# A change to a kernel

A Trainium2 kernel in raw Bass. Each change is traced through the code before it is run; then its result is given, and at the end why.

## The inputs

From the reference program:

~~~python
D_MODEL = 1024
BATCH = 1
SEQ = 1024
DEPTH = 1
DEC_BATCH = 8
DEC_SEQ = 8
PAST_LEN = 8192
PAGE_SIZE = 128
CONV_DIM = D_MODEL // 2
CONV_W = 3
GLA_HEADS = 4
GLA_DK = D_MODEL // 2
GLA_DV = D_MODEL
GLA_HEAD_K = GLA_DK // GLA_HEADS
GLA_HEAD_V = GLA_DV // GLA_HEADS
GLA_GATE_RANK = 16
GLA_GATE_TAU = 16.0
GLA_CHUNK = 16
PEER_HEADS = 8
PEER_NKEYS = 128
PEER_EXPERTS = PEER_NKEYS * PEER_NKEYS
PEER_QDIM = 256
PEER_HALF = PEER_QDIM // 2
PEER_TOPK = 16
PEER_BLOCK = 128
N_MOD = 6
EPS = 1e-6
IN_SIZES = (CONV_DIM, CONV_DIM, CONV_DIM, GLA_DK, GLA_DK, GLA_DV, GLA_DV, D_MODEL, D_MODEL, GLA_GATE_RANK)
W_IN_COLS = sum(IN_SIZES)
kernel_name = "hybrid_conv_gla_peer_decoder_step"
_drawn_inputs = setup_inputs
def setup_inputs(seed: int = 0) -> dict:
    key = jax.random.key(seed)
    ks = jax.random.split(key, 26)
    def nrm(k, shape, scale):
        return jax.random.normal(k, shape, jnp.float32) * scale
    def gain(k, width):
        return 1.0 + nrm(k, (DEPTH, width), 0.05)
    return {
        'x_prompt': nrm(ks[0], (BATCH, SEQ, D_MODEL), 1.0),
        'x_sample': nrm(ks[1], (DEC_BATCH, DEC_SEQ, D_MODEL), 1.0),
        'c_prompt': nrm(ks[2], (BATCH, D_MODEL), 1.0),
        'c_sample': nrm(ks[3], (DEC_BATCH, D_MODEL), 1.0),
        'state_conv': nrm(ks[4], (DEPTH, DEC_BATCH, CONV_W - 1, CONV_DIM), 1.0),
        'state_gla': nrm(ks[5], (DEPTH, DEC_BATCH, GLA_HEADS, GLA_HEAD_K, GLA_HEAD_V), 1.0),
        'norm_mix_pre': gain(ks[6], D_MODEL),
        'norm_mix_post': gain(ks[7], D_MODEL),
        'norm_ffn_pre': gain(ks[8], D_MODEL),
        'norm_ffn_post': gain(ks[9], D_MODEL),
        'w_ada': nrm(ks[10], (DEPTH, D_MODEL, N_MOD * D_MODEL), 0.5 * D_MODEL ** -0.5),
        'b_ada': nrm(ks[11], (DEPTH, N_MOD * D_MODEL), 0.02),
        'w_in': nrm(ks[12], (DEPTH, D_MODEL, W_IN_COLS), D_MODEL ** -0.5),
        'conv_w': nrm(ks[13], (DEPTH, CONV_W, CONV_DIM), CONV_W ** -0.5),
        'conv_b': nrm(ks[14], (DEPTH, CONV_DIM), 0.02),
        'w_alpha': nrm(ks[15], (DEPTH, GLA_GATE_RANK, GLA_DK), GLA_GATE_RANK ** -0.5),
        'b_alpha': nrm(ks[16], (DEPTH, GLA_DK), 0.1),
        'gla_norm_w': gain(ks[17], GLA_DV),
        'w_proj_a': nrm(ks[18], (DEPTH, CONV_DIM, D_MODEL), CONV_DIM ** -0.5),
        'w_proj_b': nrm(ks[19], (DEPTH, GLA_DV, D_MODEL), GLA_DV ** -0.5),
        'w_out': nrm(ks[20], (DEPTH, D_MODEL, D_MODEL), D_MODEL ** -0.5),
        'peer_wq': nrm(ks[21], (DEPTH, D_MODEL, PEER_HEADS * PEER_QDIM), D_MODEL ** -0.5),
        'peer_subkeys': nrm(ks[22], (DEPTH, PEER_HEADS, 2, PEER_NKEYS, PEER_HALF), PEER_HALF ** -0.5),
        'peer_u': nrm(ks[23], (DEPTH, PEER_EXPERTS, D_MODEL), D_MODEL ** -0.5),
        'peer_v': nrm(ks[24], (DEPTH, PEER_EXPERTS, D_MODEL), PEER_HEADS ** -0.5),
    }
def setup_inputs(seed=0):
    import zlib
    import numpy as np
    out = dict(_drawn_inputs(seed))
    spreads = {}
    factors = {'norm_ffn_post': 3.907, 'conv_b': 2.772}
    for name, (base, spread) in spreads.items():
        noise = np.random.default_rng([zlib.crc32(name.encode()), seed]).standard_normal(out[name].shape)
        drawn = base * np.exp(spread * noise) if base else spread * noise
        out[name] = __import__('jax').numpy.asarray(drawn.astype(out[name].dtype))
    for name, factor in factors.items():
        out[name] = (out[name] * factor).astype(out[name].dtype)
    return out
~~~

## The kernel

This version passes the check below. Parts that the changes do not touch are left out, as marked.

~~~python
import numpy as np
import concourse.bass as bass
from concourse import mybir
from concourse.alu_op_type import AluOpType as ALU
from contextlib import ExitStack
F32 = mybir.dt.float32
F32R = mybir.dt.float32r
BF16 = mybir.dt.bfloat16
U32 = mybir.dt.uint32
ACT = mybir.ActivationFunctionType
AX = mybir.AxisListType
P = 128
D = 1024
KD = D // P
SEQ = 1024
NSEQ, LSEQ = 8, 8
T = SEQ + NSEQ * LSEQ
NC = 1 + NSEQ
NT = -(-T // P)
TAIL = T - (NT - 1) * P
NST = NT - 1 + NSEQ
# ... lines 22 to 24 left out
H, DK, DV = 4, 128, 256
RANK = 16
TAU = 16.0
LV = 7
PH, NK, TOPK = 8, 128, 16
# ... lines 30 to 51 left out
def chunk_masks():
    sums = np.zeros((2, LV + 2, P, P), np.float32)
    pairs = np.zeros((2, LV + 1, P, P), np.float32)
    j, i = np.arange(P)[:, None], np.arange(P)[None, :]
    for kind, (n, size) in enumerate([(P, P), (TAIL, LSEQ)]):
# ... lines 57 to 65 left out
        sums[kind, LV] = ok & (j >= start) & (j <= i)
        sums[kind, LV + 1] = ok & (j > i) & (j < start + size)
        pairs[kind, LV] = ok & (i == j)
# ... lines 69 to 80 left out
    def sb(self, name, shape, dt=F32):
        return self.tensors.enter_context(self.nc.sbuf_tensor(f"{self.name}_{name}", shape, dt))
# ... lines 83 to 89 left out
def project3(nc, banks, w_hi, w_lo, rhs_hi, rhs_lo, nk):
    for bank, (t0, n) in zip(banks, TB):
        for k in range(nk):
            hi, lo = rhs_hi[:, k, t0:t0 + n], rhs_lo[:, k, t0:t0 + n]
# ... lines 94 to 97 left out
def split(nc, pool, hi, lo, raw, high, low, count):
    nc.gpsimd.tensor_copy(hi, raw).then_inc(high, 1)
    pool.wait_ge(high, count)
    nc.gpsimd.tensor_tensor(lo, raw, hi.bitcast(F32), ALU.subtract).then_inc(low, 1)
# ... lines 102 to 115 left out
def norm_roots(nc, act, s, banks, root, eps, width=D, base=0):
    for bank, (t0, n) in zip(banks, TB):
        nc.scalar.activation(root[:, t0:t0 + n], bank[:, 0:n], ACT.Ln, bias=eps[:, 0:1],
                             scale=1.0 / width).then_inc(s["logged"], 1)
    act.wait_ge(s["logged"], base + len(TB))
    nc.scalar.activation(root[:, :], root[:, :], ACT.Exp, scale=-0.5).then_inc(s["rooted"], 1)
def norm_sems(sc, tag=""):
    return {n: sc.sem(tag + n) for n in ("squared", "summed", "logged", "rooted")}
def modulate(nc, step, out, src, rstd, tmp, gain, shift, done):
    for k in range(KD):
# ... lines 126 to 133 left out
        nc.vector.tensor_tensor(otail, tail, per_sequence(shift[:, k, 1:NC]), ALU.add).then_inc(done, 1)
def residual(nc, step, x, m, rstd, tmp, gain, done):
    for k in range(KD):
# ... lines 137 to 141 left out
        step(nc.vector.scalar_tensor_tensor(out=x[:, k, 0:SEQ], in0=tmp[:, 0:SEQ], scalar=gain[:, k, 0:1],
                                            in1=x[:, k, 0:SEQ], op0=ALU.mult, op1=ALU.add))
        nc.vector.tensor_tensor(x[:, k, SEQ:T], x[:, k, SEQ:T], tmp[:, SEQ:T], ALU.add).then_inc(done, 1)
def condition_phase(nc, A, G):
    with Scope(nc, "cond") as sc:
        WN = 512
        NL = 6 * D // WN
        NBUF = 3
# ... lines 150 to 161 left out
        small_in, x_in, w_in = sc.sem("small_in"), sc.sem("x_in"), [sc.sem(f"w_in{b}") for b in range(NBUF)]
        sig, silu, w_used, r_out, t_mm, mod_out, own, ready, done, high, low = (sc.sem(n) for n in (
            "sig silu w_used r_out t_mm mod_out own ready done high low").split())
        ns = norm_sems(sc)
        PS = G["PS"]
# ... lines 167 to 169 left out
        def _(sp):
            for dst, src in ((c, A["cond"]), (bias, A["ada_bias"]), (gains, A["gains"])):
                sp.dma_start(dst[:], src).then_inc(small_in, 16)
# ... lines 173 to 190 left out
        def _(act):
            act.wait_ge(small_in, 48)
            nc.scalar.activation(sc_c[:], c[:], ACT.Sigmoid).then_inc(sig, 1)
            for n in range(NL):
                act.wait_ge(w_used, n + 1)
                if n >= 2:
                    act.wait_ge(t_mm, n - 1)
                nc.scalar.activation(rows_mod[:, n % 2, :], PS[0:NC, n % 2, 0:WN], ACT.Copy).then_inc(r_out, 1)
# ... lines 199 to 203 left out
            for k in range(KD):
                act.wait_ge(done, k + 1)
                nc.scalar.activation(h_hi[:, k, :], x[:, k, :], ACT.Copy).then_inc(high, 1)
        @block.tensor
        def _(pe):
            pe.wait_ge(ready, 6)
            pe.wait_ge(silu, 1)
            def transposes(n):
# ... lines 212 to 217 left out
                last.then_inc(t_mm, 1)
# ... lines 219 to 231 left out
        def _(dve):
            step = Steps(dve, own)
            dve.wait_ge(sig, 1)
            nc.vector.tensor_tensor(sc_c[:], sc_c[:], c[:], ALU.mult).then_inc(silu, 1)
            dve.wait_ge(small_in, 48)
            for n in range(NL):
                dve.wait_ge(t_mm, n + 1)
                nc.vector.tensor_tensor(mod[:, n * NF:(n + 1) * NF, :],
                                        PS[:, 2 + n % 2, 0:NF * NC].rearrange("p (b c) -> p b c", c=NC),
                                        bias[:, n * NF:(n + 1) * NF][:, :, None].broadcast_to([P, NF, NC]),
                                        ALU.add).then_inc(mod_out, 1)
            dve.wait_ge(mod_out, NL)
            for n, (shift, scale, gate) in enumerate(((0, 1, 2), (3, 4, 5))):
                seg = lambda q: mod[:, q * KD:(q + 1) * KD, :]
                g = lambda q: gains[:, q, :][:, :, None].broadcast_to([P, KD, NC])
                step(nc.vector.scalar_tensor_tensor(out=G["gain"][:, n], in0=seg(scale), scalar=1.0, in1=g(2 * n),
                                                    op0=ALU.add, op1=ALU.mult))
                step(nc.vector.tensor_tensor(G["gate"][:, n], seg(gate), g(2 * n + 1), ALU.mult))
                step(nc.vector.tensor_copy(G["shift"][:, n], seg(shift)))
            dve.wait_ge(ns["rooted"], 1)
            modulate(nc, step, x, x, root, tmp, G["gain"][:, 0], G["shift"][:, 0], done)
            for k in range(KD):
                dve.wait_ge(high, k + 1)
                nc.vector.tensor_tensor(h_lo[:, k, :], x[:, k, :], h_hi[:, k, :].bitcast(F32), ALU.subtract)
def heads_phase(nc, A, G):
    with Scope(nc, "gla") as sc:
        NW = 6
        NSLOT = 4
        SLOT = (0, 1, 2, 3, 0, 1)
# ... lines 261 to 287 stand in the diff
        sg = v[:].rearrange("p t e -> p (t e)")[:, 0:2 * T].rearrange("p (e t) -> p e t", e=2)
        flat = soft[:].rearrange("p t d -> p (t d)")[:, 0:T]
# ... lines 290 to 296 stand in the diff
        bank = lambda b: PS[:, b]
        tiles = [(t, rows(t), 0 if t < NT - 1 else 1) for t in range(NT)]
        assert NT % 2
        @block.sync
        def _(sp):
# ... lines 302 to 309 stand in the diff
                sp.dma_start(w[:, b % 2], A["w_heads"][i, b]).then_inc(w_in[b % 2], 16)
            for b in range(2):
                bring(0, b)
# ... lines 313 to 319 stand in the diff
                sp.dma_start(A["out_gla_s"][i], Ss[:]).then_inc(M["st_saved"], 16)
                sp.wait_ge(M["st_saved"], 32 * (i + 1))
                sp.sem_inc(M["st_free"], 1)
                sp.wait_ge(M["normed"], 2 * (i + 1))
                sp.dma_start(A["ob"][i], o[:]).then_inc(M["ob_saved"], 16)
            with sp.Fori(1, H) as i:
# ... lines 326 to 338 stand in the diff
        def _(pool):
            pool.wait_ge(M["small_in"], 128)
            split(nc, pool, lw_hi[:], lw_lo[:], w_low[:], M["lw_high"], M["lw_low"], 1)
            with pool.Fori(0, H) as i:
                for b in range(NW):
# ... lines 344 to 351 left out
                    split(nc, pool, w_hi[:, SLOT[b]], w_lo[:, SLOT[b]], w[:, b % 2], M["high"], M["low_part"], NW * i + b + 1)
        @block.tensor
        def _(pe):
# ... lines 355 to 357 left out
            for b, (t0, n) in enumerate(TB):
                for kk in range(KD):
                    hi, lo = h_hi[:, kk, t0:t0 + n], h_lo[:, kk, t0:t0 + n]
# ... lines 361 to 365 left out
            with pe.Fori(0, H) as i:
# ... lines 367 to 370 left out
                pe.wait_ge(M["rooted"], i + 1)
# ... lines 372 to 381 left out
                for t, n, _ in tiles:
                    if t >= 3:
                        pe.wait_ge(M["v_out"], NT * i + t - 2)
                    out = PS[0:n, 3 + t % 3, 0:DV]
                    for kk in range(KD):
                        hi, lo = h_hi[:, kk, t * P:t * P + n], h_lo[:, kk, t * P:t * P + n]
                        nc.tensor.matmul(out, hi, w_hi[:, 2:4, kk, :], start=(kk == 0), stop=False)
                        nc.tensor.matmul(out, hi, w_lo[:, 2:4, kk, :], start=False, stop=False)
                        last = nc.tensor.matmul(out, lo, w_hi[:, 2:4, kk, :], start=False, stop=(kk == KD - 1))
                    last.then_inc(M["v_mm"], 1)
                pe.wait_ge(M["z_abs"], 2 * i + 2)
                for b in range(2):
                    pe.wait_ge(M["low_part"], NW * i + 5 + b)
                    if b:
                        pe.wait_ge(M["v_out"], NT * i + NT)
                    for last in project3(nc, [bank(3 * b), bank(3 * b + 1), bank(3 * b + 2)], w_hi[:, b], w_lo[:, b],
# ... lines 398 to 461 stand in the diff
                    for e, src in enumerate((q, k)):
                        last = nc.tensor.matmul(PS[:, 3 + b, 0:n], G["ones"][:, :], src[:, t0:t0 + n],
                                                start=(e == 0), stop=(e == 1))
                last.then_inc(M["sums"], 1)
# ... lines 466 to 471 stand in the diff
                    nc.scalar.activation(q[:, t0:t0 + n], PS[:, b, 0:n], ACT.Copy,
                                         scale=float(DK) ** -0.5).then_inc(M["q_out"], 1)
                steps = Steps(act, M["act_own"], 4 * i)
                act.wait_ge(M["z_min"], 2 * i + 2)
                full = PS[:, 0:2, :].rearrange("p b (t d) -> p (b t) d", d=DK)
                nc.scalar.activation(soft[:, 0:NT - 1, :], full, ACT.Abs).then_inc(M["z_abs"], 1)
                nc.scalar.activation(soft[0:TAIL, NT - 1, :], PS[0:TAIL, 2, 0:DK], ACT.Abs).then_inc(M["z_abs"], 1)
                act.wait_ge(M["z_abs"], 2 * i + 2)
                for part in (soft[:, 0:NT - 1, :], soft[0:TAIL, NT - 1, :]):
                    steps(nc.scalar.activation(part, part, ACT.Exp, scale=-1.0))
                for n, part in ((P, soft[:, 0:NT - 1, :]), (TAIL, soft[0:TAIL, NT - 1, :])):
                    steps(nc.scalar.activation(part, part, ACT.Ln, bias=G["one"][0:n, 0:1]))
# ... lines 484 to 489 stand in the diff
                    nc.scalar.activation(r[:, b // 3, t0:t0 + n], PS[:, b, 0:n], ACT.Copy).then_inc(M["r_out"], 1)
# ... lines 491 to 514 stand in the diff
                act.wait_ge(M["sums"], i + 1)
                norm_roots(nc, act, {"logged": M["logged"], "rooted": M["rooted"]}, [bank(3), bank(4), bank(5)], flat,
                           G["eps"], DV, 3 * i)
                act.wait_ge(M["st_mm"], NST * (i + 1))
                nc.scalar.activation(sg, r[:], ACT.Sigmoid).then_inc(M["r_sig"], 1)
        @block.vector
        def _(dve):
            dve.wait_ge(M["small_in"], 128)
            nc.vector.memset(low[:, :], 1.0).then_inc(M["own"], 1)
            dve.wait_ge(M["own"], 1)
            dve.wait_ge(M["low_mm"], 1)
# ... lines 526 to 532 stand in the diff
                    dve.wait_ge(M["k_mm"], 3 * i + 1 + b)
# ... lines 534 to 593 stand in the diff
                dve.wait_ge(M["r_sig"], i + 1)
                for e in range(2):
                    step(nc.vector.tensor_tensor(r[:, e, :], r[:, e, :], sg[:, e, :], ALU.mult))
                    nc.vector.scalar_tensor_tensor(out=o[:, e, :], in0=o[:, e, :], scalar=gnorm[:, bass.ds(2 * i + e, 1)],
                                                   in1=r[:, e, :], op0=ALU.mult, op1=ALU.mult).then_inc(M["normed"], 1)
                assert step.n == OWN
class Weights:
    def __init__(self, sc, blocks, used, sources):
        self.n, self.used, self.sources = blocks, used, sources
        self.raw = sc.sb("w", [P, blocks, KD, P])
        self.hi, self.lo = sc.sb("w_hi", [P, blocks, KD, P], F32R), sc.sb("w_lo", [P, blocks, KD, P], F32R)
        self.high, self.low, self.passed = sc.sem("w_high"), sc.sem("w_low"), sc.sem("w_passed")
        self.landed = [sc.sem(f"w_in{b}") for b in range(blocks)]
    def bring(self, sp, steps):
        def step(i, later=True):
            for b, src in enumerate(self.sources):
                if later:
                    sp.wait_ge(self.low, self.n * (i - 1) + b + 1)
                nk = src(0).shape[1]
                sp.dma_start(self.raw[:, b, 0:nk], src(i)).then_inc(self.landed[b], 16)
        step(0, later=False)
        with sp.Fori(1, steps) as i:
            step(i)
    def split(self, nc, pool, steps):
        def step(i, later=True):
            for b, src in enumerate(self.sources):
                nk = src(0).shape[1]
                pool.wait_ge(self.landed[b], 16 * i + 16)
                if later:
                    sem, first, more = self.used(b)
                    pool.wait_ge(sem, more * (i - 1) + first)
                pool.sem_inc(self.passed, 1)
                split(nc, pool, self.hi[:, b, 0:nk], self.lo[:, b, 0:nk], self.raw[:, b, 0:nk], self.high, self.low,
                      self.n * i + b + 1)
        step(0, later=False)
        with pool.Fori(1, steps) as i:
            step(i)
# ... lines 631 to 633 left out
def split_inputs(nc, sc, tag, hi, lo, raw, source, chunks):
# ... lines 635 to 641 left out
    def highs(act):
        for k in range(chunks):
            act.wait_ge(landed[k % 2], 16 * (k // 2) + 16)
            nc.scalar.activation(hi[:, k, :], raw[:, k % 2, :], ACT.Copy).then_inc(high, 1)
    def lows(dve):
        for k in range(chunks):
            dve.wait_ge(high, k + 1)
            nc.vector.tensor_tensor(lo[:, k, :], raw[:, k % 2, :], hi[:, k, :].bitcast(F32), ALU.subtract).then_inc(low, 1)
    return fetch, highs, lows, low
def conv_phase(nc, A, G):
    with Scope(nc, "conv") as sc:
        NB = 6
        PS = G["PS"]
# ... lines 655 to 661 left out
        small_in, c_mm, h_mm, b_mm, c_out, u_out, b_out, conv_out, own, saved = (sc.sem(n) for n in (
# ... lines 663 to 668 left out
        def _(sp):
            for dst, src in ((taps, A["conv_w"]), (cbias, A["conv_b"]), (past, A["conv_state"])):
                sp.dma_start(dst[:], src).then_inc(small_in, 16)
# ... lines 672 to 681 left out
        def _(pe):
            with pe.Fori(0, CC // 2) as i:
                for n in range(NB):
                    c, kind = n // 3, n % 3
# ... lines 686 to 691 left out
                    for last in w.project(nc, pe, 2 * i + c, kind, sets(n), G["h_hi"], G["h_lo"]):
                        last.then_inc((c_mm, h_mm, b_mm)[kind], 1)
        @block.scalar
        def _(act):
            act.sem_inc(b_out, 3)
            with act.Fori(0, CC // 2) as i:
                for n in (0, 2, 3, 5):
# ... lines 699 to 704 left out
                    for b, (t0, m) in enumerate(TB):
                        act.wait_ge(mm, 6 * i + 3 * c + b + 1)
                        nc.scalar.activation(dst[:, t0:t0 + m], sets(n)[b][:, 0:m], ACT.Copy).then_inc(out, 1)
        @block.vector
        def _(dve):
            dve.sem_inc(u_out, 3)
            dve.sem_inc(conv_out, 1)
            dve.wait_ge(small_in, 48)
            step = Steps(dve, own)
            step(nc.vector.memset(up[:, 0:CW - 1], 0.0))
            with dve.Fori(0, CC // 2) as i:
                step = Steps(dve, own, 2 * OPS * i + 1)
                for c in range(2):
# ... lines 718 to 742 left out
                    nc.vector.tensor_tensor(a_in[:, ch].rearrange("p a t -> p (a t)"), y[:, :], bg[:, :],
                                            ALU.mult).then_inc(conv_out, 1)
                    dve.wait_ge(conv_out, 2 * i + c + 2)
                    assert step.n == OPS * (c + 1)
def gate_phase(nc, A, G):
    with Scope(nc, "side") as sc:
        PS = G["PS"]
        sig = sc.sb("sig", [P, 2, 2, T])
        mm, out, free = (sc.sem(n) for n in "mm out free".split())
# ... lines 752 to 788 left out
def merge_phase(nc, A, G):
    with Scope(nc, "merge") as sc:
        PS, merged = G["PS"], G["merged"]
# ... lines 792 to 795 left out
        parts = sc.sb("parts", [P, 2, T])
        mm, part, done = (sc.sem(n) for n in "mm part done".split())
# ... lines 798 to 826 left out
        def _(dve):
            dve.sem_inc(part, 6)
            lows(dve)
            with dve.Fori(0, KD) as i:
                dve.wait_ge(sig_in, 16 * i + 16)
                for n in range(2):
                    for b, (t0, m) in enumerate(TB):
                        dve.wait_ge(mm, 6 * i + 3 * n + b + 1)
                        nc.vector.tensor_tensor(parts[:, n, t0:t0 + m], sets(n)[b][:, 0:m], sig[:, n, t0:t0 + m],
                                                ALU.mult).then_inc(part, 1)
# ... lines 837 to 849 left out
        PS, merged = G["PS"], G["merged"]
# ... lines 851 to 926 left out
def keys_phase(nc, A, G):
    with Scope(nc, "keys") as sc:
        NB = 2
        PS = G["PS"]
# ... lines 931 to 941 left out
        sub_in, q_mm, q_out, s_mm, s_out, own, listed, passed, high, low, h_high, h_low, q_free, passed_pool = (sc.sem(n) for n in (
# ... lines 943 to 1034 left out
class Hidden:
    def __init__(self, sc, A, G, slots, banks, first):
        self.A, self.G, self.slots, self.banks, self.first, self.PS = A, G, slots, banks, first, G["PS"]
        self.u = sc.sb("u", [P, slots, KD, P])
        self.hi, self.lo = sc.sb("u_hi", [P, slots, KD, P], F32R), sc.sb("u_lo", [P, slots, KD, P], F32R)
        self.ge = sc.sb("ge", [P, slots, T])
        names = "u_in u_high u_low u_mm ge_out u_passed ge_free hid_saved".split()
        (_, self.high, self.low, self.mm, self.out, self.passed, self.free, _) = (sc.sem(n) for n in names)
        self.u_in = [sc.sem(f"u_in_{b}") for b in range(slots)]
        self.saved = [sc.sem(f"saved_{b}") for b in range(slots)]
    def bring(self, sp, n, slot, turn, reuse=True):
# ... lines 1046 to 1048 left out
    def split(self, nc, pool, n, slot, turn):
        pool.wait_ge(self.u_in[slot], 16 * turn + 16)
        pool.wait_ge(self.out, 3 * n + 3)
        pool.sem_inc(self.passed, 1)
        split(nc, pool, self.hi[:, slot], self.lo[:, slot], self.u[:, slot], self.high, self.low, n + 1)
    def multiply(self, nc, pe, n, slot, b):
# ... lines 1055 to 1059 left out
        for k in range(KD):
            hi, lo = h_hi[:, k, t0:t0 + m], h_lo[:, k, t0:t0 + m]
# ... lines 1062 to 1083 left out
def pick_phase(nc, A, G):
    with Scope(nc, "pick") as sc:
        PS = G["PS"]
        sums = sc.sb("sums", [P, PH, TOPK * TOPK])
# ... lines 1088 to 1094 left out
        own, t_mm, t_out, d_out, e_out, passed = (sc.sem(n) for n in "own t_mm t_out d_out e_out passed".split())
# ... lines 1096 to 1099 left out
        def tiles(eng, body):
# ... lines 1101 to 1122 left out
        def _(pool):
            def parts(i, chunks):
# ... lines 1125 to 1197 left out
def gates_phase(nc, A, G):
    with Scope(nc, "gates") as sc:
        PS, routeT = G["PS"], G["routeT"]
# ... lines 1201 to 1215 left out
        after = [units[len(units) * g // PER:len(units) * (g + 1) // PER] for g in range(PER)]
# ... lines 1217 to 1242 left out
        def _(pool):
            def parts(blk, b, last=False):
# ... lines 1245 to 1304 left out
def experts_phase(nc, A, G):
    with Scope(nc, "exp") as sc:
        PS, acc = G["PS"], G["acc"]
# ... lines 1308 to 1311 left out
        v_in, v_high, v_low, pr_out, w_high, w_low, v_mm, acc_out = (sc.sem(n) for n in (
# ... lines 1313 to 1343 left out
        def _(pe):
            def step(i, par, last_step):
                pe.wait_ge(w_low, NW * i + NW + 3)
                for m, (d, t0, n) in enumerate(v_tiles):
                    if m % len(TB) == 0:
                        pe.wait_ge(v_low, KD * i + d + 1)
                    pe.wait_ge(acc_out, NV * i + m + 1)
                    out = PS[:, m % NBANK, 0:n]
                    for c in range(CP):
                        hi, lo = w_hi[:, par, c, t0:t0 + n], w_lo[:, par, c, t0:t0 + n]
                        nc.tensor.matmul(out, v_hi[:, c, slices[d]], hi, start=(c == 0), stop=False)
                        nc.tensor.matmul(out, v_hi[:, c, slices[d]], lo, start=False, stop=False)
                        last = nc.tensor.matmul(out, v_lo[:, c, slices[d]], hi, start=False, stop=(c == CP - 1))
                    last.then_inc(v_mm, 1)
# ... lines 1358 to 1371 left out
            def step(i, par, last_step):
                if last_step:
                    return
                for d in range(KD):
                    for m in range(NW * d // KD, NW * (d + 1) // KD):
                        high_w(i + 1, m, 1 - par)
                    act.wait_ge(v_in, 16 * i + 32)
                    act.wait_ge(v_mm, NV * i + len(TB) * (d + 1))
                    high_v(d)
# ... lines 1381 to 1415 left out
            def step(i, par, last_step):
                dve.wait_ge(acc_out, NV * i + NBANK)
                for m, (d, t0, n) in enumerate(v_tiles):
                    if m % 2 == 0 and not last_step:
                        product(i + 1, m // 2)
                        if m:
                            low_w(i + 1, m // 2 - 1, 1 - par)
                    dve.wait_ge(v_mm, NV * i + m + 1)
                    nc.vector.tensor_tensor(acc[:, d, t0:t0 + n], acc[:, d, t0:t0 + n], PS[:, m % NBANK, 0:n],
                                            ALU.add).then_inc(acc_out, 1)
                if not last_step:
                    low_w(i + 1, NW - 1, 1 - par)
# ... lines 1428 to 1430 left out
        PS, acc = G["PS"], G["acc"]
# ... lines 1432 to 1461 left out
        G = {"PS": top.ps("PS", [P, 8, 512])}
# ... lines 1463 to 1494 left out
def arrange(i):
# ... lines 1496 to 1501 left out
    sums, pairs = chunk_masks()
    seq_rows = (np.arange(TAIL)[:, None] // LSEQ == np.arange(NSEQ)[None, :]).astype(np.float32)
# ... lines 1504 to 1534 left out
    arrays, A = {}, {}
    for name, a in arrange(inputs).items():
        arrays[f"in_{name}"] = a
        A[name] = nc.dram_tensor(f"in_{name}", a.shape, F32, kind="ExternalInput").ap()
    for name, shape in _OUTS.items():
        A[name] = nc.dram_tensor(name, shape, F32, kind="ExternalOutput").ap()
    for name, shape in _SCRATCH.items():
        A[name] = nc.dram_tensor(f"scratch_{name}", shape, F32, kind="Internal").ap()
# ... lines 1543 to 1550 left out
~~~

## The check

Each version is built for the chip and then run in the instruction-level simulator with its race detector on. The run must end, and the outputs must be finite and agree with the reference within bounds. A version can fail by a data race, a semaphore race, a deadlock, NaN or inf, wrong values, a read of memory that it has not written, or a refusal by the build. The simulator fills memory that was never written with NaN and refuses most reads of bytes that still belong to an earlier tile.

## Change 1, to the kernel above

~~~diff
--- before.py
+++ after.py
@@ -261,27 +261,31 @@
         h_hi, h_lo, PS = G["h_hi"], G["h_lo"], G["PS"]
         w = sc.sb("w", [P, 2, KD, P])
         w_hi, w_lo = sc.sb("w_hi", [P, NSLOT, KD, P], F32R), sc.sb("w_lo", [P, NSLOT, KD, P], F32R)
-        w_low = sc.sb("w_low", [P, KD, RANK])
         lw_hi, lw_lo = sc.sb("lw_hi", [P, KD, RANK], F32R), sc.sb("lw_lo", [P, KD, RANK], F32R)
         low = sc.sb("low", [RANK + 1, NT * P])
         w_alpha = sc.sb("w_alpha", [RANK + 1, H * DK])
         gnorm = sc.sb("gnorm", [P, 2 * H])
         q, k = sc.sb("q", [P, T]), sc.sb("k", [P, T])
         v = sc.sb("v", [P, NT, DV])
-        g = sc.sb("g", [P, NT, DK])
+        g_hi, g_lo = sc.sb("g_hi", [P, NT, DK], F32R), sc.sb("g_lo", [P, NT, DK], F32R)
         soft = sc.sb("soft", [P, NT, DK])
+        w_low = soft[:, 0, :].rearrange("p (k r) -> p k r", k=KD)
         r = sc.sb("r", [P, 2, T])
         o = sc.sb("o", [P, 2, T])
         E = sc.sb("E", [P, 2, LV + 2, P])
-        Q, K = sc.sb("Q", [P, LV, P]), sc.sb("K", [P, LV + 1, P])
-        Qc = sc.sb("Qc", [P, 2, P])
+        Qc = sc.sb("Qc", [P, 3, P])
+        decayed = sc.sb("decayed", [P, 4])
+        least = r[:].rearrange("p e t -> p (e t)")[:, 0:NT * DK].rearrange("p (t d) -> p t d", d=DK)
         sT = sc.sb("sT", [P, P])
         kT = sc.sb("kT", [P, P])
         seq_rows = sc.sb("seq_rows", [TAIL, NSEQ])
         S = sc.sb("S", [P, DV])
         Ss = sc.sb("Ss", [P, NSEQ, DV])
-        sums, pairs = sc.sb("sums", [P, LV + 2, P]), sc.sb("pairs", [P, LV + 1, P])
-        sums_s, pairs_s = sc.sb("sums_s", [TAIL, LV + 2, TAIL]), sc.sb("pairs_s", [TAIL, LV + 1, TAIL])
+        odd = Ss[:].rearrange("p s e -> p (s e)").rearrange("p (n l i) -> p n l i", n=2, i=P)
+        Q2 = (sc.sb("Q", [P, LV, P]), odd[:, 0, 0:LV])
+        K2 = (sc.sb("K", [P, LV + 1, P]), odd[:, 1, 0:LV + 1])
+        sums, pairs = sc.sb("sums", [P, LV + 2, P], F32R), sc.sb("pairs", [P, LV + 1, P])
+        sums_s, pairs_s = sc.sb("sums_s", [TAIL, LV + 2, TAIL], F32R), sc.sb("pairs_s", [TAIL, LV + 1, TAIL])
         SUMS, PAIRS = (sums, sums_s), (pairs, pairs_s)
         prod = soft[:, 0:LV + 1, :]
         kTs = E[0:TAIL, 1, 0:NSEQ, :]
@@ -290,7 +294,7 @@
         names = ("small_in low_ready low_mm q_mm k_mm q_out k_out z_mm z_min z_abs g_ready v_mm v_out r_mm r_out r_sig "
                  "e_mm e_exp qk s_mm s_red t_mm t_out o_mm o_out st_mm st_out kts st_in st_saved st_free "
                  "sq_ready sums own act_own scaled normed o_free ob_saved high low_part passed lw_high lw_low "
-                 "logged rooted").split()
+                 "logged rooted masked masks_set g_high").split()
         M = {n: sc.sem(n) for n in names}
         w_in = [sc.sem(f"w_in{b}") for b in range(2)]
         block = sc.block()
@@ -302,8 +306,8 @@
             sp.sem_inc(M["st_free"], 1)
             sp.sem_inc(M["o_free"], 1)
             for dst, src in ((w_low, A["w_low"]), (w_alpha, A["w_alpha"]), (gnorm, A["gla_norm"]),
-                             (seq_rows, A["seq_rows"]), (sums, A["mask_sums"][:, 0]), (pairs, A["mask_pairs"][:, 0]),
-                             (sums_s, A["mask_sums"][0:TAIL, 1, :, 0:TAIL]),
+                             (seq_rows, A["seq_rows"]), (E[:, 0], A["mask_sums"][:, 0]), (pairs, A["mask_pairs"][:, 0]),
+                             (E[0:TAIL, 1, :, 0:TAIL], A["mask_sums"][0:TAIL, 1, :, 0:TAIL]),
                              (pairs_s, A["mask_pairs"][0:TAIL, 1, :, 0:TAIL])):
                 sp.dma_start(dst[:], src).then_inc(M["small_in"], 16)
             def bring(i, b):
@@ -313,7 +317,9 @@
             for b in range(2, NW):
                 sp.wait_ge(M["low_part"], b - 1)
                 bring(0, b)
-            sp.dma_start(Ss[:], A["state"][0]).then_inc(M["st_in"], 16)
+            def states(i):
+                sp.wait_ge(M["s_mm"], NT * i + NT - 1)
+                sp.dma_start(Ss[:], A["state"][i]).then_inc(M["st_in"], 16)
             def put(i):
                 sp.wait_ge(M["st_out"], NST * (i + 1))
                 sp.dma_start(A["out_gla_p"][i], S[:]).then_inc(M["st_saved"], 16)
@@ -326,13 +332,14 @@
                 for b in range(2):
                     sp.wait_ge(M["low_part"], NW * i + b - 1)
                     bring(i, b)
+                states(i - 1)
                 put(i - 1)
-                sp.dma_start(Ss[:], A["state"][i]).then_inc(M["st_in"], 16)
                 for b in range(2, NW):
                     sp.wait_ge(M["low_part"], NW * i + b - 1)
                     bring(i, b)
                 sp.wait_ge(M["ob_saved"], 16 * i)
                 sp.sem_inc(M["o_free"], 1)
+            states(H - 1)
             put(H - 1)
             sp.wait_ge(M["ob_saved"], 16 * H)
         @block.gpsimd
@@ -398,64 +405,71 @@
                                          h_hi, h_lo, KD):
                         last.then_inc(M["r_mm"], 1)
                 pe.wait_ge(M["r_out"], 6 * i + 6)
-                pe.wait_ge(M["g_ready"], 2 * i + 2)
+                pe.wait_ge(M["g_ready"], 4 * i + 4)
                 def exponents(t, n, kind):
                     if t >= 1:
                         pe.wait_ge(M["e_exp"], NT * i + t)
                     for b in range(3):
-                        last = nc.tensor.matmul(PS[:, b, 0:384].rearrange("p (l i) -> p l i", l=3)[:, :, 0:n],
-                                                g[0:n, t, :], SUMS[kind][0:n, 3 * b:3 * b + 3, 0:n],
-                                                start=True, stop=True)
+                        out = PS[:, b, 0:384].rearrange("p (l i) -> p l i", l=3)[:, :, 0:n]
+                        mask = SUMS[kind][0:n, 3 * b:3 * b + 3, 0:n]
+                        nc.tensor.matmul(out, g_hi[0:n, t, :], mask, start=True, stop=False)
+                        last = nc.tensor.matmul(out, g_lo[0:n, t, :], mask, start=False, stop=True)
                     last.then_inc(M["e_mm"], 1)
+                def results(t, n, kind):
+                    if t >= 1:
+                        pe.wait_ge(M["st_out"], NST * i + t)
+                        pe.wait_ge(M["o_out"], NT * i + t)
+                    for e in range(2) if t >= 1 else ():
+                        nc.tensor.matmul(PS[:, 6, e * P:e * P + n], S[:, e * P:(e + 1) * P], Qc[:, t % 3, 0:n],
+                                         start=(e == 0), stop=False, skip_group_check=True)
+                    pe.wait_ge(M["s_red"], NT * i + t + 1)
+                    for e in range(2):
+                        last = nc.tensor.matmul(PS[:, 6, e * P:e * P + n], v[0:n, t, e * P:(e + 1) * P],
+                                                sT[0:n, 0:n], start=(t == 0 and e == 0), stop=True,
+                                                skip_group_check=True)
+                    last.then_inc(M["o_mm"], 1)
+                    pe.wait_ge(M["t_out"], NT * i + t + 1)
+                    nc.tensor.matmul(PS[:, 7, 0:DV], kT[0:n, :], v[0:n, t, :],
+                                     start=True, stop=True).then_inc(M["st_mm"], 1)
                 exponents(*tiles[0])
+                exponents(*tiles[1])
                 for t, n, kind in tiles:
-                    if t + 1 < NT:
-                        exponents(*tiles[t + 1])
+                    Q, K = Q2[t % 2], K2[t % 2]
                     pe.wait_ge(M["qk"], 3 * (NT * i + t) + 3)
                     if t >= 1:
-                        pe.wait_ge(M["s_red"], NT * i + t)
                         pe.wait_ge(M["t_out"], NT * i + t)
                     nc.tensor.transpose(PS[:, 5, 0:DK], K[:, LV, :], G["ident"][:, :]).then_inc(M["t_mm"], 1)
+                    if t >= 1:
+                        pe.wait_ge(M["masked"], NT * i + t)
                     for l in range(LV + 1):
                         lhs = K[:, l, 0:n] if l < LV else k[:, t * P:t * P + n]
                         rhs = Q[:, l, 0:n] if l < LV else q[:, t * P:t * P + n]
                         last = nc.tensor.matmul(PS[0:n, 3 + l // 4, l % 4 * P:l % 4 * P + n], lhs, rhs,
                                                 start=True, stop=True)
                     last.then_inc(M["s_mm"], 1)
-                    if t < NT - 1:
-                        pe.wait_ge(M["t_out"], NT * i + t + 1)
-                        if t >= 1:
-                            pe.wait_ge(M["st_out"], NST * i + t)
-                            pe.wait_ge(M["o_out"], NT * i + t)
-                        for e in range(2) if t >= 1 else ():
-                            nc.tensor.matmul(PS[:, 6, e * P:e * P + n], S[:, e * P:(e + 1) * P], Qc[:, t % 2, 0:n],
-                                             start=(e == 0), stop=False, skip_group_check=True)
-                        nc.tensor.matmul(PS[:, 7, 0:DV], kT[0:n, :], v[0:n, t, :],
-                                         start=True, stop=True).then_inc(M["st_mm"], 1)
-                        pe.wait_ge(M["s_red"], NT * i + t + 1)
-                        for e in range(2):
-                            last = nc.tensor.matmul(PS[:, 6, e * P:e * P + n], v[0:n, t, e * P:(e + 1) * P],
-                                                    sT[0:n, 0:n], start=(t == 0 and e == 0), stop=True,
-                                                    skip_group_check=True)
-                        last.then_inc(M["o_mm"], 1)
-                    else:
-                        pe.wait_ge(M["s_red"], NT * i + t + 1)
-                        pe.wait_ge(M["o_out"], NT * i + t)
-                        pe.wait_ge(M["st_in"], 16 * i + 16)
-                        for e in range(2):
-                            last = nc.tensor.matmul(PS[:, 6, e * P:e * P + n], v[0:n, t, e * P:(e + 1) * P],
-                                                    sT[0:n, 0:n], start=True, stop=False)
-                            for s in range(NSEQ):
-                                last = nc.tensor.matmul(PS[:, 6, e * P + s * LSEQ:e * P + (s + 1) * LSEQ],
-                                                        Ss[:, s, e * P:(e + 1) * P],
-                                                        Qc[:, t % 2, s * LSEQ:(s + 1) * LSEQ],
-                                                        start=False, stop=(s == NSEQ - 1))
-                        last.then_inc(M["o_mm"], 1)
-                        pe.wait_ge(M["kts"], i + 1)
-                        for s in range(NSEQ):
-                            pe.wait_ge(M["st_out"], NST * i + NT - 1 + max(s - 1, 0))
-                            nc.tensor.matmul(PS[:, 7 if s % 2 else 4, 0:DV], kTs[:, s, :], v[0:n, t, :],
-                                             start=True, stop=True).then_inc(M["st_mm"], 1)
+                    if t >= 1:
+                        results(*tiles[t - 1])
+                    if t + 2 < NT:
+                        exponents(*tiles[t + 2])
+                t, n, kind = tiles[NT - 1]
+                pe.wait_ge(M["s_red"], NT * i + t + 1)
+                pe.wait_ge(M["o_out"], NT * i + t)
+                pe.wait_ge(M["st_in"], 16 * i + 16)
+                for e in range(2):
+                    last = nc.tensor.matmul(PS[:, 6, e * P:e * P + n], v[0:n, t, e * P:(e + 1) * P],
+                                            sT[0:n, 0:n], start=True, stop=False)
+                    for s in range(NSEQ):
+                        last = nc.tensor.matmul(PS[:, 6, e * P + s * LSEQ:e * P + (s + 1) * LSEQ],
+                                                Ss[:, s, e * P:(e + 1) * P],
+                                                Qc[:, t % 3, s * LSEQ:(s + 1) * LSEQ],
+                                                start=False, stop=(s == NSEQ - 1))
+                last.then_inc(M["o_mm"], 1)
+                pe.wait_ge(M["kts"], i + 1)
+                pe.wait_ge(M["masked"], NT * i + NT)
+                for s in range(NSEQ):
+                    pe.wait_ge(M["st_out"], NST * i + NT - 1 + max(s - 1, 0))
+                    nc.tensor.matmul(PS[:, 7 if s % 2 else 4, 0:DV], kTs[:, s, :], v[0:n, t, :],
+                                     start=True, stop=True).then_inc(M["st_mm"], 1)
                 pe.wait_ge(M["sq_ready"], i + 1)
                 pe.wait_ge(M["st_out"], NST * (i + 1))
                 for b, (t0, n) in enumerate(TB):
@@ -466,6 +480,10 @@
         @block.scalar
         def _(act):
             act.sem_inc(M["rooted"], 1)
+            act.wait_ge(M["small_in"], 128)
+            nc.scalar.activation(sums[:], E[:, 0], ACT.Copy).then_inc(M["masks_set"], 1)
+            nc.scalar.activation(sums_s[:], E[0:TAIL, 1, :, 0:TAIL], ACT.Copy).then_inc(M["masks_set"], 1)
+            act.wait_ge(M["masks_set"], 2)
             with act.Fori(0, H) as i:
                 for b, (t0, n) in enumerate(TB):
                     act.wait_ge(M["q_mm"], 3 * i + 1 + b)
@@ -484,6 +502,11 @@
                 for t, n, _ in tiles:
                     act.wait_ge(M["v_mm"], NT * i + t + 1 + NT)
                     nc.scalar.activation(v[0:n, t, :], PS[0:n, 3 + t % 3, 0:DV], ACT.Copy).then_inc(M["v_out"], 1)
+                    if t == 3:
+                        act.wait_ge(M["g_ready"], 4 * i + 2)
+                        nc.scalar.activation(g_hi[:, 0:NT - 1, :], soft[:, 0:NT - 1, :], ACT.Copy).then_inc(M["g_high"], 1)
+                        nc.scalar.activation(g_hi[0:TAIL, NT - 1, :], soft[0:TAIL, NT - 1, :],
+                                             ACT.Copy).then_inc(M["g_high"], 1)
                 for b in range(6):
                     act.wait_ge(M["r_mm"], 6 * i + b + 1 + 6)
                     t0, n = TB[b % 3]
@@ -491,24 +514,28 @@
                 def exps(t, n, kind):
                     act.wait_ge(M["e_mm"], NT * i + t + 1)
                     if t >= 2:
-                        act.wait_ge(M["st_out"], NST * i + t - 1)
+                        act.wait_ge(M["qk"], 3 * (NT * i + t - 2) + 3)
                     src = PS[:, 0:3, 0:384].rearrange("p b (l i) -> p b l i", l=3)[:, :, :, 0:n]
                     dst = E[:, t % 2].rearrange("p (b l) i -> p b l i", l=3)[:, :, :, 0:n]
                     nc.scalar.activation(dst, src, ACT.Exp).then_inc(M["e_exp"], 1)
-                exps(*tiles[0])
-                for t, n, kind in tiles:
-                    if t + 1 < NT:
-                        exps(*tiles[t + 1])
-                    act.wait_ge(M["t_mm"], NT * i + t + 1)
-                    if t >= 1:
-                        act.wait_ge(M["st_mm"], NST * i + t)
-                    nc.scalar.activation(kT[0:n, :], PS[0:n, 5, 0:DK], ACT.Copy).then_inc(M["t_out"], 1)
+                def output(t, n, kind):
                     act.wait_ge(M["o_mm"], NT * i + t + 1)
                     if t == 0:
                         act.wait_ge(M["o_free"], i + 1)
                     nc.scalar.activation(o[:, :, t * P:t * P + n],
                                          PS[:, 6, 0:2 * P].rearrange("p (e i) -> p e i", e=2)[:, :, 0:n],
                                          ACT.Copy).then_inc(M["o_out"], 1)
+                exps(*tiles[0])
+                exps(*tiles[1])
+                for t, n, kind in tiles:
+                    if t >= 1:
+                        output(*tiles[t - 1])
+                        act.wait_ge(M["st_mm"], NST * i + t)
+                    act.wait_ge(M["t_mm"], NT * i + t + 1)
+                    nc.scalar.activation(kT[0:n, :], PS[0:n, 5, 0:DK], ACT.Copy).then_inc(M["t_out"], 1)
+                    if t + 2 < NT:
+                        exps(*tiles[t + 2])
+                output(*tiles[NT - 1])
                 act.wait_ge(M["o_out"], NT * i + NT)
                 nc.scalar.activation(q[:, :], o[:, 0, :], ACT.Square)
                 nc.scalar.activation(k[:, :], o[:, 1, :], ACT.Square).then_inc(M["sq_ready"], 1)
@@ -526,7 +553,7 @@
             for b, (t0, n) in enumerate(TB):
                 last = nc.vector.tensor_copy(low[0:RANK, t0:t0 + n], PS[0:RANK, b, 0:n])
             last.then_inc(M["low_ready"], 1)
-            OWN = NT + 4
+            OWN = 4
             with dve.Fori(0, H) as i:
                 step = Steps(dve, M["own"], OWN * i + 1)
                 for b, (t0, n) in enumerate(TB):
@@ -534,60 +561,72 @@
                     nc.vector.tensor_copy(k[:, t0:t0 + n], PS[:, 3 + b, 0:n]).then_inc(M["k_out"], 1)
                 dve.wait_ge(M["z_mm"], i + 1)
                 full = PS[:, 0:2, :].rearrange("p b (t d) -> p (b t) d", d=DK)
-                nc.vector.tensor_scalar(g[:, 0:NT - 1, :], full, 0.0, 1.0 / TAU, ALU.min, ALU.mult).then_inc(M["z_min"], 1)
-                nc.vector.tensor_scalar(g[0:TAIL, NT - 1, :], PS[0:TAIL, 2, 0:DK], 0.0, 1.0 / TAU,
+                nc.vector.tensor_scalar(least[:, 0:NT - 1, :], full, 0.0, 1.0 / TAU, ALU.min, ALU.mult).then_inc(M["z_min"], 1)
+                nc.vector.tensor_scalar(least[0:TAIL, NT - 1, :], PS[0:TAIL, 2, 0:DK], 0.0, 1.0 / TAU,
                                         ALU.min, ALU.mult).then_inc(M["z_min"], 1)
                 dve.wait_ge(M["z_min"], 2 * i + 2)
                 dve.wait_ge(M["act_own"], 4 * i + 4)
-                for gg, ss in ((g[:, 0:NT - 1, :], soft[:, 0:NT - 1, :]), (g[0:TAIL, NT - 1, :], soft[0:TAIL, NT - 1, :])):
-                    nc.vector.scalar_tensor_tensor(out=gg, in0=ss, scalar=-1.0 / TAU, in1=gg, op0=ALU.mult,
+                parts = [tuple(a[0:n, t] for a in (soft, least, g_hi, g_lo))
+                         for n, t in ((P, slice(0, NT - 1)), (TAIL, slice(NT - 1, NT)))]
+                for gg, low_z, _, _ in parts:
+                    nc.vector.scalar_tensor_tensor(out=gg, in0=gg, scalar=-1.0 / TAU, in1=low_z, op0=ALU.mult,
                                                    op1=ALU.add).then_inc(M["g_ready"], 1)
+                dve.wait_ge(M["g_high"], 2 * i + 2)
+                for gg, _, hi, lo in parts:
+                    nc.vector.tensor_tensor(lo, gg, hi.bitcast(F32), ALU.subtract).then_inc(M["g_ready"], 1)
+                dve.wait_ge(M["g_ready"], 4 * i + 4)
                 def decay(t, n, kind):
-                    tok, Et = slice(t * P, t * P + n), E[:, t % 2]
+                    tok, Et, Q, K = slice(t * P, t * P + n), E[:, t % 2], Q2[t % 2], K2[t % 2]
                     dve.wait_ge(M["e_exp"], NT * i + t + 1)
+                    if t >= 4:
+                        dve.wait_ge(M["st_out"], NST * i + t - 3)
+                    if t < NT - 1:
+                        nc.vector.tensor_copy(decayed[:, t % 4:t % 4 + 1], Et[:, LV, n - 1:n])
                     nc.vector.tensor_tensor(Q[:, :, 0:n], Et[:, 0:LV, 0:n],
                                             q[:, None, tok].broadcast_to([P, LV, n]), ALU.mult).then_inc(M["qk"], 1)
                     nc.vector.tensor_tensor(K[:, 0:LV, 0:n], Et[:, 0:LV, 0:n],
                                             k[:, None, tok].broadcast_to([P, LV, n]), ALU.mult).then_inc(M["qk"], 1)
-                    nc.vector.tensor_tensor(Qc[:, t % 2, 0:n], Et[:, LV, 0:n], q[:, tok], ALU.mult)
+                    nc.vector.tensor_tensor(Qc[:, t % 3, 0:n], Et[:, LV, 0:n], q[:, tok], ALU.mult)
                     nc.vector.tensor_tensor(K[:, LV, 0:n], Et[:, LV + 1, 0:n], k[:, tok], ALU.mult).then_inc(M["qk"], 1)
+                def state(t, n, kind):
+                    dve.wait_ge(M["st_mm"], NST * i + t + 1)
+                    if t == 0:
+                        nc.vector.tensor_copy(S[:, :], PS[:, 7, 0:DV]).then_inc(M["st_out"], 1)
+                    else:
+                        dve.wait_ge(M["st_out"], NST * i + t)
+                        nc.vector.scalar_tensor_tensor(out=S[:, :], in0=S[:, :], scalar=decayed[:, t % 4:t % 4 + 1],
+                                                       in1=PS[:, 7, 0:DV], op0=ALU.mult,
+                                                       op1=ALU.add).then_inc(M["st_out"], 1)
                 decay(*tiles[0])
+                dve.wait_ge(M["st_free"], i + 1)
+                decay(*tiles[1])
                 for t, n, kind in tiles:
-                    Et = E[:, t % 2]
                     dve.wait_ge(M["s_mm"], NT * i + t + 1)
-                    if t + 1 < NT:
-                        if t >= 1:
-                            dve.wait_ge(M["o_mm"], NT * i + t)
-                        decay(*tiles[t + 1])
-                    step(nc.vector.tensor_tensor(prod[0:n, :, 0:n],
-                                                 PS[0:n, 3:5, :].rearrange("p b (l i) -> p (b l) i", i=P)[:, :, 0:n],
-                                                 PAIRS[kind][0:n, :, 0:n], ALU.mult))
+                    if t >= 1:
+                        dve.wait_ge(M["s_red"], NT * i + t)
+                    nc.vector.tensor_tensor(prod[0:n, :, 0:n],
+                                            PS[0:n, 3:5, :].rearrange("p b (l i) -> p (b l) i", i=P)[:, :, 0:n],
+                                            PAIRS[kind][0:n, :, 0:n], ALU.mult).then_inc(M["masked"], 1)
+                    dve.wait_ge(M["masked"], NT * i + t + 1)
                     if t >= 1:
                         dve.wait_ge(M["o_mm"], NT * i + t)
                     nc.vector.tensor_reduce(sT[0:n, 0:n], prod[0:n, :, 0:n].rearrange("p l i -> p i l"), AX.X,
                                             ALU.add).then_inc(M["s_red"], 1)
-                    if t < NT - 1:
-                        dve.wait_ge(M["st_mm"], NST * i + t + 1)
-                        if t == 0:
-                            dve.wait_ge(M["st_free"], i + 1)
-                            nc.vector.tensor_copy(S[:, :], PS[:, 7, 0:DV]).then_inc(M["st_out"], 1)
-                        else:
-                            dve.wait_ge(M["st_out"], NST * i + t)
-                            nc.vector.scalar_tensor_tensor(out=S[:, :], in0=S[:, :], scalar=Et[:, LV, n - 1:n],
-                                                           in1=PS[:, 7, 0:DV], op0=ALU.mult,
-                                                           op1=ALU.add).then_inc(M["st_out"], 1)
-                    else:
-                        dve.wait_ge(M["t_out"], NT * i + NT)
-                        dve.wait_ge(M["st_out"], NST * i + NT - 1)
-                        nc.vector.tensor_tensor(kTs, kT[0:n, None, :].broadcast_to([n, NSEQ, DK]),
-                                                seq_rows[:, :, None].broadcast_to([n, NSEQ, DK]),
-                                                ALU.mult).then_inc(M["kts"], 1)
-                        for s in range(NSEQ):
-                            dve.wait_ge(M["st_mm"], NST * i + NT + s)
-                            nc.vector.scalar_tensor_tensor(out=Ss[:, s, :], in0=Ss[:, s, :],
-                                                           scalar=Et[:, LV, (s + 1) * LSEQ - 1:(s + 1) * LSEQ],
-                                                           in1=PS[:, 7 if s % 2 else 4, 0:DV], op0=ALU.mult,
-                                                           op1=ALU.add).then_inc(M["st_out"], 1)
+                    if t >= 1:
+                        state(*tiles[t - 1])
+                    if t + 2 < NT:
+                        decay(*tiles[t + 2])
+                Et = E[:, (NT - 1) % 2]
+                dve.wait_ge(M["t_out"], NT * i + NT)
+                nc.vector.tensor_tensor(kTs, kT[0:n, None, :].broadcast_to([n, NSEQ, DK]),
+                                        seq_rows[:, :, None].broadcast_to([n, NSEQ, DK]),
+                                        ALU.mult).then_inc(M["kts"], 1)
+                for s in range(NSEQ):
+                    dve.wait_ge(M["st_mm"], NST * i + NT + s)
+                    nc.vector.scalar_tensor_tensor(out=Ss[:, s, :], in0=Ss[:, s, :],
+                                                   scalar=Et[:, LV, (s + 1) * LSEQ - 1:(s + 1) * LSEQ],
+                                                   in1=PS[:, 7 if s % 2 else 4, 0:DV], op0=ALU.mult,
+                                                   op1=ALU.add).then_inc(M["st_out"], 1)
                 dve.wait_ge(M["rooted"], i + 2)
                 for e in range(2):
                     step(nc.vector.tensor_tensor(o[:, e, :], o[:, e, :], flat, ALU.mult))
~~~

### Trace

1. The hunks, in order.
 - Allocations: `g` becomes `g_hi`, `g_lo` (F32R). `w_low` becomes a view of `soft`, `least` a view of `r`, and the odd Q/K buffers (`odd`) a view of `Ss`. `Qc` has 3 slots, `decayed` is new, and the sums masks are F32R.
 - Semaphores: `masked`, `masks_set`, `g_high` are added.
 - Sync: the sums masks land in `E`; `states(i)` loads `Ss` after an `s_mm` wait.
 - PE: exponents run two tiles ahead with two matmuls per bank; `results` lags one tile; banks 0-7 as before.
 - ACT: mask copies, `g_hi` copies, `output` lagging.
 - DVE: `g_ready` now counts 4 per head; `decay` two ahead, `state` one behind; `OWN` is 4.

2. Shapes and views. T=1088, NT=9, TAIL=64, NST=16. `w_low` needs KD*RANK = 128 floats, one DK row of `soft`. `least` needs 1152 floats of the 2176 in `r`. `odd` is 2*8*128 = 2048 floats, exactly `Ss` (8*256); Q takes 7 rows and K takes 8.

3. Space, in bytes per partition.
 - w 8192, w_hi/w_lo 32768, lw 1024, low 4608, w_alpha 2048, gnorm 32, q/k 8704, v 9216, g_hi/g_lo 9216, soft 4608, r and o 17408, E 9216, Q/K 7680, Qc 1536, decayed 16, sT/kT 1024, seq_rows 32, S 1024, Ss 8192, sums/pairs 8704, sums_s/pairs_s 4352. The sum is 139600.
 - If `h_hi` and `h_lo` are both resident at [P, 8, 1088], they add 69632, giving 209232. The Trainium skill's SBUF page gives about 208 KiB usable, leaving about 3,600 for the globals.
 - Visible globals: gain, gate and shift at 576 each, ident and ones at 512 each, plus eps and one, roughly 2.8 KB. This fits by under 1 KB. The global allocations are left out, so a small risk stays.

4. Is `w_low` overwritten before the split reads it? ACT writes `soft` first at Abs, after `z_min`. That needs z, which needs `low`, which needs the gpsimd split. The chain runs through `dve.wait_ge(M["low_mm"], 1)`.

5. Masks. DMAs fill `E[:, 0]` and `E[0:TAIL, 1, :, 0:TAIL]`; ACT waits `small_in` 128, copies to `sums` and `sums_s`, and waits `masks_set` 2. PE has no direct wait on `masks_set`. It waits `g_ready` 4i+4, whose last two increments follow `g_high`, issued by ACT after its own mask wait. ACT's later exps overwrite `E` only after these copies. Both matmul operands are F32R, written by ACT or DVE as F32R; the 0/1 masks are exact and hi+lo keeps the precision of `g`.

6. Gate counts. For i=0, DVE makes `least`, then `soft` in place, so `g_ready`=2. ACT at t==3 waits 2, writes `g_hi`, `g_high`=2. DVE waits 2, writes `g_lo`, `g_ready`=4, and PE passes. For i=3 the values are 14, 8, 16. Does ACT's `r` copy overwrite `least` early? It comes after ACT's wait at 4i+2, signalled by the reads of `least`. PE's V loop needs `v_out` while ACT sits at t==3; `g_ready` 4i+2 needs only z and `act_own`, both earlier, so no cycle forms.

7. First trips. PE does exponents(0), then exponents(1) after `e_exp` 1. At t=0 it waits `qk` 3, transposes, makes s, then exponents(2) after `e_exp` 2, which ACT gives without further waits. DVE at t=0: `s_mm` 1, masked 1, `s_red` 1, then decay(2) on `e_exp` 3. ACT gives that after `t_out` 1, `e_mm` 3 and `qk` 3. PE at t=1 waits `qk` 6, `t_out` 1, masked 1, then results(0) on `s_red` 1 and `t_out` 1. ACT at t=1 takes `o_mm` 1 and `st_mm` 1. Every wait points to an earlier trip or an earlier line of the trip.

8. Middle trip, t=4. PE needs `qk` 15, from decay(4) at DVE trip 2; that needs `e_exp` 5 from ACT trip 2, on `e_mm` 5 from PE trip 2. results(3) needs `st_out` 3 (state(2), DVE trip 3) and `o_out` 3 (ACT trip 4 runs output(3), trip 3 ran output(2)). These are all available, so there is no deadlock.

9. Slot reuse. decay(t+2) writes Q/K of parity t after `s_mm` t+1, when PE has finished both transpose and products. It writes `Qc[(t+2)%3]`, last read by results(t-1); DVE has already waited `o_mm` t. `decayed` slots recur after four tiles, and state(t-4) is covered by `st_out` t-3. ACT overwrites E after `qk` of tile t-2; the `decayed` copy precedes those increments on DVE, a strict FIFO, so the old `st_out` wait is no longer needed.

10. PSUM. Banks 3 and 4: PE waits `masked` t. Bank 5 waits `t_out` t. Bank 6 waits `o_out` t. Bank 7 waits `st_out` t. In `results`, bank 6 is opened with start on e=0 only; the e=1 columns then find clear bits and overwrite, as the Trainium skill's PSUM page states for one `first_mm` per bank. With S absent at t=0, `start=(t == 0 and e == 0)` gives the same. Bank 4 in the sequence tail waits `masked` NT*i+NT before s=0.

11. kT and sT. ACT rewrites `kT` after `st_mm` NST*i+t, following results(t-1). DVE rewrites `sT` after `o_mm` t. `prod` waits `s_red` t before rewriting.

12. `Ss` as both odd buffers and state. Could the load land on a live odd buffer? `states` waits `s_mm` 9i+8, tile 7's products; the last tile, 8, is even (`assert NT % 2`). PE uses states only after `st_in` 16i+16. In the next head, decay(1) writes `odd` after `dve.wait_ge(M["st_free"], i + 1)`, given once both saves completed. `states(i-1)` sits before `put(i-1)`, and its `s_mm` needs weights, `st_free` and `o_free` already supplied, so sync does not block itself.

13. Last tile. `st_mm` has counted 8; DVE waits 9+s and PE waits 8+max(s-1,0). kTs overwrites E slot 1, last used by tile 7 on DVE itself; the column factors come from slot 0. The K transpose of the 64-column tile also reads columns tile 6 wrote, and only 64 output rows are copied. `OWN`=4 equals the two `o` and two `r` steps.

14. Weighing. No unordered pair, cycle or unwritten read appears in the printed lines. The riskiest new access is the `Ss` overlay, closed by `sp.wait_ge(M["s_mm"], NT * i + NT - 1)` and the `st_free` wait. The remaining risk is the narrow SBUF margin. The forecast is a pass.

Verdict before the run: it passes the check (chance of passing: 84 in 100).

### Result

The version failed with a data race.

~~~text
RaceCondition: Single-core race (core 0)
WRITE(gla_r) without proper synchronization with prior op READ(gla_r) which is DVE instruction #157, but this WRITE is only synchronized with DVE instructions through #156.
Prior Instruction I-2317 : DVE TensorScalarPtr out=[dt.float32@gla_o_set+1088:[[2176, 128], [1, 1088]]] in=[dt.float32@gla_o_set+1088:[[2176, 128], [1, 1088]], dt.float32@gla_gnorm_set:R[DVE_tmp_2322][[8, 128], [1, 1]], dt.float32@gla_r_set+1088:[[2176, 128], [1, 1088]]] op0=AluOpType.mult reverse0=False op1=AluOpType.mult reverse1=False apply_transpose=False is_tensor_scalar_addr=False is_scalar_tensor_tensor=True is_tensor_tensor_scan=False negate_second_output=False  update:S[gla_normed]++1
Current Instruction I-2071 : DVE TensorScalarPtr out=[dt.float32@gla_r_set+1024:[[2176, 64], [1, 128]]] in=[dt.float32@all_PS_set+1024:[[4096, 64], [1, 128]], 0, 0.0625] op0=AluOpType.min reverse0=False op1=AluOpType.mult reverse1=False apply_transpose=False is_tensor_scalar_addr=False is_scalar_tensor_tensor=False is_tensor_tensor_scan=False negate_second_output=False  update:S[gla_z_min]++1
~~~

## Trying a fix

The message names a write of `r` by I-2071, the 64-row `least` operation that increments `z_min`, against the read of `r[:, 1, :]` by I-2317, DVE #157, which increments `normed`. The write covers elements 1024 to 1151 of `r`; the read covers 1088 to 2175, so 1088 to 1151 overlap. I-2317 ends head i and I-2071 runs in head i+1. The last `step` covers #156, but no DVE wait covers #157: only sync waits for `normed`, and program order alone does not order the pair. The line that makes `least` a view of `r` set this off; step 6 checked only the later copy into `r`. DVE must await both `normed` increments before the next head. A wait at the loop's end covers both `least` writes and keeps the overlay.

~~~diff
--- before.py
+++ after.py
@@ -636,4 +636,5 @@
                     nc.vector.scalar_tensor_tensor(out=o[:, e, :], in0=o[:, e, :], scalar=gnorm[:, bass.ds(2 * i + e, 1)],
                                                    in1=r[:, e, :], op0=ALU.mult, op1=ALU.mult).then_inc(M["normed"], 1)
+                dve.wait_ge(M["normed"], 2 * i + 2)
                 assert step.n == OWN
 class Weights:
~~~

Each head adds two to `normed`, so `2 * i + 2` counts exactly the two reads just issued, and the next `least` writes follow both. DVE itself makes these increments, so no cycle or stray count arises; `OWN` stays 4 and no space is used. The remaining risk is a fault in a later head that this race hid. The `Ss`, `Qc`, `decayed` and `E` reuses across heads are covered by waits on `st_free`, `o_mm`, `st_mm` and `e_mm`, so a pass is likely. Chance of passing: 88 in 100.

The patched version passed the check.

The run confirms that awaiting both `normed` increments lets the whole check pass, so this race hid no second fault that the check finds. The try asks for more than the message needs: the first product's read was already covered by the wait through #156, so only the second increment was missing, and a wait for it anywhere before the second `least` write would have ordered the pair. The patch adds the wait that the checker demands; it was not run on a chip. It keeps the `least` overlay.

## Why change 1 failed

The rule that decides the case comes from the message: the checker demands a wait or an explicit drain even between two DVE instructions, for a write after a read as well.

Before the change the next writer of `r` was ACT's copy, behind `act.wait_ge(M["z_min"], 2 * i + 2)`, which counts increments that DVE makes after the last read of `r`.

On a chip this is likely harmless: DVE is strict FIFO, and the `k` copies and the first `least` write stand between.

The trace in hindsight. Step 6 stopped short. It asked "Does ACT's `r` copy overwrite `least` early?" and tested only the accesses after the new writes. It did not look at the earlier readers of `r`, in the previous head; no step crossed the back edge of `dve.Fori(0, H)` for `r`. Step 13 even counted the "two `r` steps" without noticing that the instruction after each of those two increments `normed`, which DVE does not await.

The alias line, the row length 1088 of `r` set against the 1152 floats of `least`, and the list of waiters on `normed` would have shown it.

The change moved the next write of `r` onto DVE, ahead of the `z_min` increments that had covered ACT's copy.

Step 14's "No unordered pair" is therefore false, and the riskiest overlay was `r`, not `Ss`. The byte sum of step 3 recounts to 139600, and the space was not the fault.

To carry over. When a buffer in a loop becomes a view of another, list that other buffer's last readers and writers, those of the previous trip included, and find the wait that covers each before the new writes to the same bytes. Do so also where both accesses are on DVE, since this checker does not accept program order alone there; a wait for the increment of a later DVE compute instruction (not of a `sem_inc` or nop) covers the earlier compute instructions too.
